# A change to a kernel

A Trainium2 kernel in raw Bass. Each change is traced through the code before it is run; then its result is given, and at the end why.

## The inputs

From the reference program:

~~~python
D_MODEL = 1024
BATCH = 1
SEQ = 512
DEPTH = 1
GRID_W = 64
CTX_LEN = 256
EPS = 1e-6
MLA_HEADS = 8
MLA_NOPE = 64
MLA_ROPE = 32
MLA_V_HEAD = 64
MLA_Q_LORA = 384
MLA_KV_LORA = 256
MLA_WIDTH = MLA_HEADS * MLA_V_HEAD
MLA_SCALE = (MLA_NOPE + MLA_ROPE) ** -0.5
ROPE_AXIS_DIM = MLA_ROPE // 2
ROPE_THETA = 10000.0
Q_BLOCK = 128
GLA_HEADS = 4
GLA_HEAD_K = 128
GLA_HEAD_V = 128
GLA_KEY = GLA_HEADS * GLA_HEAD_K
GLA_VALUE = GLA_HEADS * GLA_HEAD_V
GLA_QSCALE = GLA_HEAD_K ** -0.5
GATE_RANK = 16
GATE_NORM = 16.0
GLA_CHUNK = 64
D_FF = 2816
CONV_W = 3
IN_SPLITS = (MLA_Q_LORA, MLA_KV_LORA, MLA_ROPE, GLA_KEY, GLA_KEY, GLA_VALUE, GLA_VALUE, 2 * GATE_RANK, 2 * D_MODEL)
IN_COLS = sum(IN_SPLITS)
DEPTH_2 = 4
N_MIXERS = 3
N_A = (DEPTH_2 + 2) // 3
N_B = (DEPTH_2 + 1) // 3
N_C = DEPTH_2 // 3
D_RNN = 1280
A_HEADS = 16
A_HEAD_DIM = D_RNN // A_HEADS
A_CONV = 4
LRU_C = 8.0
D_SGU = D_MODEL
SGU_CHUNK = 128
SGU_GROUPS = 8
SGU_GROUP_DIM = D_SGU // SGU_GROUPS
C_CONV = 3
def setup_inputs(seed=0):
    out = dict(first_inputs(seed))
    for name, value in second_inputs(seed + 1).items():
        if name != "x":
            out[name + "_2"] = value
    return out
def setup_inputs(seed=0):
    import zlib
    import numpy as np
    out = dict(_drawn_inputs(seed))
    spreads = {}
    factors = {'b_ada': 2.752,
     'norm1_g': 3.047,
     'q_norm_g': 8.0,
     'kv_norm_g': 7.597,
     'gla_b_decay': 6.361,
     'gla_norm_g': 6.332,
     'conv_b': 39.556,
     'a_gate_a_b_2': 3.757,
     'norm2_g': 7.045}
    for name, (base, spread) in spreads.items():
        noise = np.random.default_rng([zlib.crc32(name.encode()), seed]).standard_normal(out[name].shape)
        drawn = base * np.exp(spread * noise) if base else spread * noise
        out[name] = jnp.asarray(drawn.astype(out[name].dtype))
    for name, factor in factors.items():
        out[name] = (out[name] * factor).astype(out[name].dtype)
    return out
~~~

## The kernel

This version passes the check below. Parts that the changes do not touch are left out, as marked.

~~~python
from contextlib import ExitStack
import numpy as np
import concourse.bass as bass
from concourse import mybir
F32 = mybir.dt.float32
F32R = mybir.dt.float32r
ALU = mybir.AluOpType
ACT = mybir.ActivationFunctionType
AX = mybir.AxisListType
P = 128
D = 1024
KT = D // P
T = 512
C = 256
TC = T + C
# ... lines 16 to 18 left out
SLOTS = 4
BANKS = 4
TP = 8
LAYERS = 4
RT = 1280 // P
# ... lines 24 to 30 left out
def own(gate, i):
    return ("own", (gate, i), None)
# ... lines 33 to 47 left out
QL, KVL = 384 // P, 256 // P
HEADS, NOPE, ROPE = 8, 64, 32
QK = NOPE + ROPE
MLA_SCALE = float(QK) ** -0.5
GH = 4
# ... lines 53 to 58 left out
GRID_W, GRID_H = 64, T // 64
ADA_SLOTS = 4
# ... lines 61 to 66 left out
OUT_AHEAD = OUT_Q + QL
AHEAD = [("q", 0), ("r", 0), ("r", 1)]
OUT_MISC = OUT_AHEAD + len(AHEAD)
# ... lines 70 to 72 left out
OUT_KVNORM = OUT_QNORM + 1
GLA_STEPS = 2 * GH
def gla_outputs():
    at, n = {part: OUT_AHEAD + i for i, part in enumerate(AHEAD)}, OUT_KVNORM + 2
    for name, i, count in gla_order():
        at[name, i] = n
# ... lines 79 to 121 left out
class Turn:
# ... lines 123 to 126 left out
    def value(self, count, per_turn=None):
        if self.it is None:
            return count
        return self.it * (self.rate if per_turn is None else per_turn) + count
def build(nc, io, names, upto=None, start_x=False):
    n_panels = io["weights"].shape[0]
    with ExitStack() as whole:
        def sem(name):
# ... lines 135 to 140 stand in the diff
        w_raw = sb("w_raw", [P, SLOTS, TP * P])
        w_hi = sb("w_hi", [P, SLOTS, TP * P], F32R)
        w_lo = sb("w_lo", [P, SLOTS, TP * P], F32R)
        table = sb("table", [P, names["width"]])
# ... lines 145 to 147 left out
        square = norms[:, 0:2, :]
# ... lines 149 to 152 left out
        def col(name, i=0):
            return table[:, names[name] + i:names[name] + i + 1]
# ... lines 155 to 168 left out
                cnv_hi=([P, KT, T], F32R), cnv_lo=([P, KT, T], F32R))
        M = memory
        acc = whole.enter_context(nc.psum_tensor("acc", [P, BANKS, T], F32))
        stat = whole.enter_context(nc.psum_tensor("stat", [P, T], F32))
# ... lines 173 to 178 stand in the diff
        out_taken = [sem(f"out_taken{b}") for b in range(BANKS)]
        const_in = sem("const_in")
        x_in = sem("x_in")
        squared = sem("squared")
# ... lines 183 to 242 left out
            first_out["mix", layer] = n
            n += (A_OUTS, B_OUTS, C_OUTS)[layer % 3]
            first_out["mlp", layer] = n
            n += M_OUTS
# ... lines 247 to 252 stand in the diff
            return acc[:, o % BANKS, :]
        def scan_input(half, i):
            if half == 0:
                return M["rec_u"][:, i, :]
# ... lines 257 to 259 left out
        def wait_made(eng, o, turn=None):
            eng.wait_ge(out_made, turn.value(o + 1) if turn else o + 1)
        def wait_taken(eng, o, turn=None):
            v = o // BANKS + 1
            eng.wait_ge(out_taken[o % BANKS], turn.value(v, turn.rate // BANKS) if turn else v)
# ... lines 265 to 282 left out
            if part in GATE_SIDE:
                return [side[:, 0, :], side[:, 1, :], stat[:, :], side[:, 2, :]][GATE_SIDE.index(part)]
            return bank(gate_out(inst, half, part))
        def wait_gate_made(eng, inst, half, part):
            if part in GATE_SIDE:
# ... lines 288 to 293 stand in the diff
            else:
                wait_taken(eng, gate_out(inst, half, ("x", i)))
        with ExitStack() as first:
            def fb(name, shape, dt=F32):
                return first.enter_context(nc.sbuf_tensor(name, shape, dt))
# ... lines 299 to 303 left out
            rope = fb("rope", [P, T])
# ... lines 305 to 309 left out
            with nc.sbuf_tensor("ada", [P, ADA_SLOTS, D], F32) as ada:
# ... lines 311 to 313 left out
            with ExitStack() as part:
                def fa(name, shape, dt=F32):
                    return part.enter_context(nc.sbuf_tensor(name, shape, dt))
                with ExitStack() as norm_part:
                    xc = norm_part.enter_context(nc.sbuf_tensor("xc", [P, KT, C], F32))
                    with nc.sbuf_tensor("ada_n", [P, 2, D], F32) as ada_n:
                        pass
                    norm_part.enter_context(nc.sbuf_tensor("ada_n_room", [P, 2, D], F32))
                    cvec = norm_part.enter_context(nc.sbuf_tensor("cvec", [P, D], F32))
                    norm_part.enter_context(nc.sbuf_tensor("mod_room", [P, D], F32))
                    mod_rows = norm_part.enter_context(nc.sbuf_tensor("mod_rows", [P, D], F32))
                    ada_more = norm_part.enter_context(nc.sbuf_tensor("ada_more", [P, ADA_FIRST - 2 - ADA_SLOTS, D], F32))
                with nc.sbuf_tensor("low_square", [P, QL * T + KVL * TC], F32) as low_square:
                    pass
                zb = fa("zb", [P, TC])
                ln = fa("ln", [P, TC])
                b_cum = fa("b_cum", [P, TC])
                kd = fa("kd", [P, TC])
                qe = fa("qe", [P, T])
                ke = fa("ke", [P, T])
                kd_tok = fa("kd_tok", [P, KB, P])
                a_t = fa("a_t", [P, 4, P])
# ... lines 336 to 349 stand in the diff
                gr = fa("gr", [P, 2, T])
                chunk_decay = fa("chunk_decay", [P, 2, NCH])
            with ExitStack() as part:
                om_hi = fa("om_hi", [P, 4, T], F32R)
                om_lo = fa("om_lo", [P, 4, T], F32R)
                with ExitStack() as att:
                    def ft(name, shape, dt=F32):
                        return att.enter_context(nc.sbuf_tensor(name, shape, dt))
                    q_t = ft("q_t", [P, HEADS, T])
                    k_t = ft("k_t", [P, HEADS, TC])
                    v_mla = ft("v_mla", [P, KB, T])
                    with nc.sbuf_tensor("kv_hi", [P, KVL, TC], F32R) as kv_hi:
# ... lines 362 to 369 left out
            main.close()
            with ExitStack() as part:
                ff_hi = fa("ff_hi", [P, 2, 8, T], F32R)
                ff_lo = fa("ff_lo", [P, 2, 8, T], F32R)
                ff_conv = fa("ff_conv", [P, 2, T])
# ... lines 375 to 381 stand in the diff
               [(x_blocks[:, 12:16, :], norm_blocks[:, 0:2, :]), (norm_blocks[:, 2:6, :], norm_blocks[:, 6:8, :])]]
        def p_block(group, head, b):
            return p_t[group % 2][head][b // 4][:, b % 4, :]
        o_norm = square_sum
        key_spread = norms[:, 3:5, :].rearrange("p n t -> p (n t)")
        q_rope = [square[:, 0, :], rstd]
        kv_lo = om_lo[:, :, :].rearrange("p k t -> p (k t)")[:, 0:KVL * TC].rearrange("p (k t) -> p k t", k=KVL)
        tail = [t[:, :, :].rearrange("p k c -> p (k c)") for t in (hc_hi, hc_lo)]
        zq_hi = [tail[0][:, 3 * T:4 * T], tail[1][:, 0:T], tail[1][:, T:2 * T]]
        zq_lo = [tail[1][:, 2 * T:3 * T], tail[1][:, 3 * T:4 * T], zq_tail[:, :]]
        ada_slot = [ada[:, s, :] for s in range(ADA_SLOTS)]
        ada_slot += [ada_more[:, s, :] for s in range(ADA_FIRST - 2 - ADA_SLOTS)] + [ada_n[:, s, :] for s in range(2)]
# ... lines 394 to 399 stand in the diff
        vec_in = sem("vec_in")
        silu_made = sem("silu_made")
        ada_sums = sem("ada_sums")
        ada_kept = sem("ada_kept")
# ... lines 404 to 427 left out
        lr_hi = sem("lr_hi")
        lr_lo = sem("lr_lo")
        rope_in = sem("rope_in")
# ... lines 431 to 472 left out
        def first_block_sp(sp, load_panel):
            def load_ada(m):
# ... lines 475 to 479 left out
                sp.dma_start(ada_slot[slot], io["ada"][m]).then_inc(ada_in[slot], 16)
            sp.dma_start(x[:, 0:KT // 2, :], io["x"][:, 0:KT // 2, :]).then_inc(x_in, 16)
# ... lines 482 to 487 left out
            sp.dma_start(xc[:, :, :], io["ctx"]).then_inc(ctx_in, 16)
            sp.dma_start(cvec[:, :], io["cvec"]).then_inc(vec_in, 16)
            for n in range(2, SLOTS):
                load_panel(sp, n, n)
            for n in range(SLOTS, 2 * SLOTS):
                sp.wait_ge(panel_made, n - SLOTS + 1)
                load_panel(sp, n % SLOTS, n)
            for i, m in enumerate(range(ADA_FIRST, 6 * KT)):
                load_ada(m)
                if i % 4 == 3:
                    n = 2 * SLOTS + i // 4
                    sp.wait_ge(panel_made, n - SLOTS + 1)
                    load_panel(sp, n % SLOTS, n)
        def first_block_pe(pe, turn, next_tile, mm, begin_out, project, tile, norm_sum, skip_to_panel):
# ... lines 502 to 528 left out
            def first_two():
                a, b = begin_out(), begin_out()
                pe.wait_ge(panel_made, 1)
                for k in range(KT + SECOND_LAG):
# ... lines 533 to 541 left out
                    if j == 0:
                        pe.wait_ge(panel_made, 2)
                    if j >= 0:
                        cols = slice(P * j, P * j + P)
                        ins = mm(b, w_hi[:, 1, cols], h_hi[:, j, :], j == 0, False)
                        if j == KT - 1:
                            ins.then_inc(panel_used, 1)
# ... lines 549 to 565 left out
            for k in range(KT):
                pe.wait_ge(squared, KT + k + 1)
                pe.matmul(stat[:, 0:C], ones[:, :], ctx_squares[:, k, :], start=(k == 0), stop=(k == KT - 1)).then_inc(summed, 1)
# ... lines 569 to 575 left out
            for k in range(KT):
                if k % 2 == 0:
                    slot, _ = next_tile()
                    tile[0] += TP - 1
                cols = slice(T * (k % 2), T * (k % 2) + T)
                for tb in range(KB):
                    hi, lo = (h_hi, h_lo) if tb < 4 else (hc_hi, hc_lo)
# ... lines 583 to 591 left out
            def token_sums(tiles, n, at):
                out = begin_out()
                for b in range(n):
                    for k in range(tiles):
                        ins = pe.matmul(out[:, P * b:P * b + P], low_square[:, at(k, b):at(k, b) + P], ones[:, :],
                                        start=(k == 0), stop=(k == tiles - 1))
                ins.then_inc(out_made, 1)
            token_sums(QL, 4, lambda k, b: T * k + P * b)
            token_sums(KVL, 4, lambda k, b: QL * T + TC * k + P * b)
            token_sums(KVL, KB - 4, lambda k, b: QL * T + TC * k + T + P * b)
            def gla_part(name, i):
                assert turn.out == OUT_GLA[name, i]
                if name == "k":
                    both(h_parts, hc_parts, T, C)
                if name in ("q", "r"):
# ... lines 607 to 619 stand in the diff
                    if i == 0:
                        pe.wait_ge(small_in, 16)
                    for b0, b1 in ((0, 4), (4, KB)):
                        out = begin_out()
                        for b in range(b0, b1):
# ... lines 625 to 656 left out
                if name == "spread":
                    pe.wait_ge(head_diag, i + 1)
                    out = begin_out()
                    pe.matmul(out[:, :], ones[:, :], square[:, i % 2, :], start=True, stop=True).then_inc(out_made, 1)
# ... lines 661 to 696 left out
            for pair in range(HEADS // 2):
                both([(kv_hi[:, k, 0:T], kv_lo[:, k, 0:T]) for k in range(KVL)],
                     [(kv_hi[:, k, T:TC], kv_lo[:, k, T:TC]) for k in range(KVL)], T, C,
                     (lambda k: pe.wait_ge(lr_lo, QL + k + 1)) if pair == 0 else None)
            slot, _ = next_tile()
# ... lines 702 to 726 left out
            def values(group, blocks):
                pair, half = group // 2, group % 2
                if blocks[0] == 0:
                    pe.wait_ge(turned_taken, GROUP * (group + 1))
                    if group == 0:
                        wait_taken(pe, OUT_V + KB - 1)
                        pe.wait_ge(gla_y, GH)
                    if half == 0 and pair >= 2:
                        pe.wait_ge(om_lo_made, pair - 1)
                for b in blocks:
                    for head in range(2):
                        rows = slice(64 * head, 64 * head + 64)
# ... lines 739 to 788 left out
        def first_block_act(act, feed):
# ... lines 790 to 793 left out
            def link(ins):
                steps[0] += 1
                ins.then_inc(act_chain, 1)
                act.wait_ge(act_chain, steps[0])
            act.dma_start(c_cols[:, :, :], io["c_cols"]).then_inc(c_in, 16)
            act.dma_start(x[:, KT // 2:, :], io["x"][:, KT // 2:, :]).then_inc(x_in, 16)
            act.dma_start(identity[:, :], io["identity"]).then_inc(small_in, 16)
            act.dma_start(rope[:, :], io["rope"]).then_inc(mix_in, 16)
# ... lines 802 to 805 left out
            def sq(k, norm, src):
# ... lines 807 to 809 left out
                act.activation(squares(norm, k), src[:, k, 0:w], ACT.Square).then_inc(squared, 1)
            def root_of(norm):
# ... lines 812 to 820 left out
                act.activation(root[:, 0:w], stat[:, 0:w], ACT.Sqrt, bias=col("eps"), scale=1.0 / D).then_inc(root_made, 1)
            def modulated(n0, src, hi):
                for k in range(KT):
                    act.wait_ge(n_scaled_made, n0 + k + 1)
                    act.activation(hi[:, k, :], src[:, k, :], ACT.Copy).then_inc(h_hi_made, 1)
# ... lines 826 to 829 left out
            act.activation(mod_rows[:, 0:T], ada_rows, ACT.Copy).then_inc(ada_kept, 1)
            act.wait_ge(rstd_made, 1)
            for k in range(KT):
                act.wait_ge(n_scaled_made, k + 1)
                act.activation(h_hi[:, k, :], x[:, k, :], ACT.Copy).then_inc(h_hi_made, 1)
# ... lines 835 to 837 left out
            def take(o, out, func=ACT.Copy, width=T, **kw):
                wait_made(act, o)
                act.activation(out, bank(o)[:, 0:width], func, **kw).then_inc(out_taken[o % BANKS], 1)
            def take_root(o, out, n, count):
                wait_made(act, o)
                act.activation(out, bank(o)[:, 0:P * n:P], ACT.Sqrt, bias=col("eps"), scale=1.0 / count).then_inc(out_taken[o % BANKS], 1)
            def gla_take(name, h):
# ... lines 845 to 855 left out
                if name == "r":
                    if h >= 2:
                        act.wait_ge(gla_y, h - 1)
                    take(o, gr[:, h % 2, :], func=ACT.Silu)
            root_of(1)
            for m in range(2):
                take(OUT_Q + m, z_q[:, m, :])
            act.wait_ge(vec_in, 16)
            act.activation(cvec[:, :], cvec[:, :], ACT.Silu).then_inc(silu_made, 1)
            modulated(KT, xc, hc_hi)
# ... lines 866 to 875 stand in the diff
            for o in [*range(OUT_Q, OUT_AHEAD), *range(OUT_KV, OUT_GV)]:
                wait_taken(act, o)
            for k in range(QL):
                act.activation(low_square[:, T * k:T * k + T], z_q[:, k, :], ACT.Square)
            for k in range(KVL):
                at = QL * T + TC * k
                ins = act.activation(low_square[:, at:at + TC], z_kv[:, k, :], ACT.Square)
            ins.then_inc(lr_sq, 1)
            for tb in range(4):
                take(OUT_GV + tb, v_tok[:, tb, :])
# ... lines 886 to 889 left out
            def gate_logs(u):
# ... lines 891 to 899 left out
                act.activation(ln[:, :], ln[:, :], ACT.Ln, bias=col("one")).then_inc(gla_ln, 1)
# ... lines 901 to 914 left out
            def head_square(h):
# ... lines 916 to 918 left out
                act.activation(square[:, h % 2, :], side[:, h % 2, :], ACT.Square).then_inc(gla_sq, 1)
# ... lines 920 to 932 left out
            def head_output_high(h):
                act.wait_ge(gla_y, h + 1)
                act.activation(og_hi[:, h, :], o_norm[:, :], ACT.Copy).then_inc(og_hi_made, 1)
# ... lines 936 to 941 left out
            for u in range(GLA_STEPS):
# ... lines 943 to 961 left out
                if u == GLA_STEPS - 3:
                    for k in range(QL):
                        act.activation(zq_hi[k], z_q[:, k, :], ACT.Copy, scale=col("q_norm", k)).then_inc(lr_hi, 1)
# ... lines 965 to 967 left out
            act.dma_start(rope_q[:, :, :], io["rope_q"]).then_inc(rope_in, 16)
# ... lines 969 to 973 left out
            for k in range(KVL):
                act.activation(kv_hi[:, k, :], z_kv[:, k, :], ACT.Copy).then_inc(lr_hi, 1)
# ... lines 976 to 979 left out
            for pair in range(HEADS // 2):
# ... lines 981 to 985 left out
                act.activation(q_t[0:64, 2 * pair + 1, :], bank(o)[64:P, :], ACT.Copy).then_inc(out_taken[o % BANKS], 1)
            for pair in range(HEADS // 2):
# ... lines 988 to 990 left out
                act.activation(k_t[0:64, 2 * pair + 1, 0:T], bank(o)[64:P, :], ACT.Copy).then_inc(out_taken[o % BANKS], 1)
# ... lines 992 to 994 left out
            def exps(u):
# ... lines 996 to 999 left out
                for i, (c0, c1) in enumerate(((0, T), (T, TC))):
                    act.activation(prob[:, u % 2, c0:c1], bank(o + i)[:, 0:c1 - c0], ACT.Exp, scale=score_scale[:, 0, qb:qb + 1],
                                   bias=att_stat[:, u % 2, 1:2], accum_out=att_stat[:, u % 2, 2 + i:3 + i])\
                       .then_inc(out_taken[(o + i) % BANKS], 1)
            def pair_high(pair):
                act.wait_ge(att_o, pair + 1)
                act.activation(om_hi[:, pair, :], side[:, pair % 2, :], ACT.Copy).then_inc(om_hi_made, 1)
            exps(0)
            for u in range(UNITS):
# ... lines 1009 to 1016 left out
                act.activation(high_blocks[:, :, cols], stat[:, 0:2 * P].rearrange("p (b q) -> p b q", b=2),
                               ACT.Copy).then_inc(turned_taken, 1)
            pair_high(HEADS // 2 - 1)
            for k in range(KT):
                act.dma_start(x[:, k, :], io["x"][:, k, :]).then_inc(x_in, 16)
# ... lines 1022 to 1024 left out
            act.activation(rec_cl[:, 1, :], rec_cl[:, 0, :], ACT.Ln, bias=col("one")).then_inc(rec_cl_ln, 1)
            for m in range(KT):
# ... lines 1027 to 1032 left out
                act.activation(mg_hi[:, m, :], gate_m[:, m % 2, :], ACT.Copy).then_inc(mg_hi_made, 1)
# ... lines 1034 to 1037 left out
            for k in range(KT):
                act.wait_ge(n_scaled_made, 2 * KT + k + 1)
                act.activation(h_hi[:, k, :], spare_bank[k % 2], ACT.Identity, bias=mod[:, 3 * KT + k, 0:1]).then_inc(h_hi_made, 1)
            def high(group, i):
                j = FF1_GROUPS[group][i]
                wait_taken(act, out_ff_up(group) + 2 * i + 1)
                act.activation(ff_hi[:, group % 2, i, :], spare_bank[j % 2], ACT.Copy).then_inc(ff_hi_made, 1)
# ... lines 1045 to 1054 left out
            for k in range(KT):
                wait_taken(act, o + k)
                act.wait_ge(summed, KT * NORM0 + k - 1)
                act.activation(spare_bank[k % 2], x[:, k, :], ACT.Square, scale=col("final1", k)).then_inc(squared, 1)
# ... lines 1059 to 1064 left out
                act.activation(h_hi[:, k, :], x[:, k, :], ACT.Copy, scale=gain2[:, KT + k:KT + k + 1]).then_inc(h_hi_made, 1)
        last_of = [slice(CHUNK - 1, CHUNK), slice(0, 1)]
        def first_block_dve(dve, feed, feed_low):
            steps = [0]
            def link(ins):
                steps[0] += 1
                ins.then_inc(dve_chain, 1)
                dve.wait_ge(dve_chain, steps[0])
            def take(ins, o):
                ins.then_inc(out_taken[o % BANKS], 1)
                wait_taken(dve, o)
            def own(ins, s, count):
                ins.then_inc(s, 1)
                dve.wait_ge(s, count)
# ... lines 1079 to 1095 left out
            def modulated(n0, src, hi, lo, s):
                for k in range(KT + 1):
# ... lines 1098 to 1100 left out
                    if k:
                        dve.wait_ge(h_hi_made, n0 + k)
                        dve.tensor_tensor(lo[:, k - 1, :], src[:, k - 1, :], hi[:, k - 1, :].bitcast(F32),
                                          ALU.subtract).then_inc(h_lo_made, 1)
# ... lines 1105 to 1111 left out
            def gains(s):
                dve.wait_ge(ada_turned, 1)
                at = names["b_ada"]
# ... lines 1115 to 1130 left out
            modulated(KT, xc, hc_hi, hc_lo, 1)
            dve.wait_ge(silu_made, 2)
            dve.wait_ge(h_lo_made, 2 * KT)
            for m in range(ADA_FIRST, ADA_FIRST + KT):
                ada_product(m)
# ... lines 1136 to 1149 stand in the diff
            link(dve.tensor_tensor(mod[:, ADA_FIRST:, 0], products[:, ADA_FIRST:, 0],
                                   table[:, names["b_ada"] + ADA_FIRST:names["b_ada"] + 6 * KT], ALU.add))
            own(dve.scalar_tensor_tensor(out=gain2[:, 0:KT], in0=mod[:, 4 * KT:5 * KT, 0], scalar=1.0,
                                         in1=table[:, names["norm2"]:names["norm2"] + KT], op0=ALU.add, op1=ALU.mult),
                gains_made, 3)
            own(dve.tensor_tensor(gain2[:, KT:2 * KT], table[:, names["final1"]:names["final1"] + KT],
# ... lines 1156 to 1271 left out
            for k in range(KVL):
                dve.wait_ge(lr_hi, QL + k + 1)
# ... lines 1274 to 1353 left out
            for k in range(KT + 1):
# ... lines 1355 to 1359 left out
                if k:
                    dve.wait_ge(h_hi_made, 2 * KT + k)
                    dve.scalar_tensor_tensor(out=h_lo[:, k - 1, :], in0=spare_bank[(k - 1) % 2], scalar=mod[:, 3 * KT + k - 1, 0:1],
                                             in1=h_hi[:, k - 1, :].bitcast(F32), op0=ALU.add, op1=ALU.subtract).then_inc(h_lo_made, 1)
            def grid(ap):
                return ap.rearrange("p (r c) -> p r c", r=GRID_H)
            def convolved(o, j):
                src, conv = grid(bank(o)), grid(ff_conv[:, j % 2, :])
# ... lines 1368 to 1370 left out
                for tap in around:
                    r, c = tap // 3 - 1, tap % 3 - 1
                    r0, r1, c0, c1 = max(0, -r), GRID_H - max(0, r), max(0, -c), GRID_W - max(0, c)
# ... lines 1374 to 1388 left out
            def up(group):
                first, n = out_ff_up(group), len(FF1_GROUPS[group])
# ... lines 1391 to 1399 left out
            def both_sums(k):
# ... lines 1401 to 1415 left out
                dve.scalar_tensor_tensor(out=h_lo[:, k, :], in0=x[:, k, :], scalar=gain2[:, KT + k:KT + k + 1],
                                         in1=h_hi[:, k, :].bitcast(F32), op0=ALU.mult, op1=ALU.subtract).then_inc(h_lo_made, 1)
# ... lines 1418 to 1429 left out
        def load_panel(eng, slot, panel):
            eng.dma_start(w_raw[:, slot, :], io["weights"][panel].rearrange("p t c -> p (t c)")).then_inc(raw_in[slot], 16)
        block = whole.enter_context(nc.Block())
        @block.sync
        def _(sp):
            sp.dma_start(table[:, :], io["table"]).then_inc(const_in, 16)
            sp.dma_start(ones[:, :], io["ones"]).then_inc(const_in, 16)
            sp.dma_start(sgu_mask[:, :], io["sgu_mask"]).then_inc(const_in, 16)
            if start_x:
                for k in range(KT):
                    sp.dma_start(x[:, k, :], io["x"][:, k, :]).then_inc(x_in, 16)
# ... lines 1441 to 1447 left out
            with sp.Fori(0, turns) as it:
                for slot in range(SLOTS):
                    sp.wait_ge(panel_made, it * SLOTS + (lead - SLOTS + slot + 1))
                    load_panel(sp, slot, it * SLOTS + (lead + slot))
            for n in range(lead + SLOTS * turns, n_panels):
                sp.wait_ge(panel_made, n - SLOTS + 1)
                load_panel(sp, n % SLOTS, n)
            for k in range(KT):
                sp.wait_ge(scaled, k + 1)
                sp.dma_start(io["out"][:, k, :], x[:, k, :]).then_inc(result_out, 16)
            sp.wait_ge(result_out, 16 * KT)
        @block.gpsimd
        def _(pool):
            half = TP * P // 2
            def high(slot):
                pool.tensor_scalar(w_hi[:, slot, 0:half], w_raw[:, slot, 0:half], 1.0, 1.0, ALU.mult, ALU.mult)
# ... lines 1464 to 1478 stand in the diff
            for n in range(SLOTS - 1):
                low_then_high(n, n + 1, 16, None)
            first = SLOTS - 1
            turns = (n_panels - 1 - first) // SLOTS
            with pool.Fori(0, turns) as it:
                for j in range(SLOTS):
                    low_then_high((first + j) % SLOTS, it * SLOTS + (first + j + 1), it * 16 + 32, it * SLOTS + (j + 1))
            for n in range(first + SLOTS * turns, n_panels):
# ... lines 1487 to 1489 left out
        def _(pe):
# ... lines 1491 to 1494 left out
            def next_tile():
# ... lines 1496 to 1498 left out
                if t % TP == 0:
                    pe.wait_ge(panel_made, turn.value(t // TP + 1))
                    pending[0] = t >= TP
                return slot, slice(P * (t % TP), P * (t % TP) + P)
            def mm(out, lhs, rhs, start, stop, group=False):
                ins = pe.matmul(out, lhs, rhs, start=start, stop=stop, skip_group_check=group)
                if pending[0]:
                    ins.then_inc(panel_used, 1)
# ... lines 1507 to 1511 left out
            def begin_out():
                o = turn.out
                turn.out += 1
                if o >= BANKS:
                    v = o // BANKS
                    pe.wait_ge(out_taken[o % BANKS], turn.value(v, turn.rate // BANKS))
# ... lines 1518 to 1530 left out
            def down_in_two(parts, ready):
                outs = []
                for ks in (range(0, HALF), range(HALF, len(parts))):
                    for i in range(BANKS):
# ... lines 1535 to 1537 left out
                        for k in ks:
# ... lines 1539 to 1541 left out
                            hi, lo = parts[k]
# ... lines 1543 to 1558 left out
            def recurrent(inst, norm):
# ... lines 1560 to 1570 left out
                def gate_products(half):
# ... lines 1572 to 1585 left out
                    for kind, a, b in GATE_STEPS:
                        slot, cols = next_tile()
                        if kind == "own":
# ... lines 1589 to 1592 left out
                            hi, lo = rec[m]
# ... lines 1594 to 1609 left out
                for half in range(2):
                    for m in range(HALF):
# ... lines 1612 to 1615 left out
                        if half == 0 and m == 0:
                            norm_sum(norm)
                            if inst == 0:
                                pe.wait_ge(own_summed, KT)
                                pe.matmul(side[:, 0, :], ones[:, :], square[:, 0, :], start=True, stop=True).then_inc(own_stat, 1)
# ... lines 1621 to 1626 left out
            def spatial(norm):
                for half in range(2):
                    outs = []
                    for k in range(KT):
                        if k % 2 == 0:
                            slot, _ = next_tile()
# ... lines 1633 to 1708 left out
        def _(act):
            def feed(k, norm, gain, x_ready, h_free):
# ... lines 1711 to 1714 left out
                if gain is not None:
                    if k == 0 and h_free:
                        wait_made(act, h_free - 1)
                    act.activation(h_hi[:, k, :], x[:, k, :], ACT.Copy, scale=col(*gain_at(gain, k))).then_inc(h_hi_made, 1)
# ... lines 1719 to 1724 left out
            def recurrent(inst, layer, norm):
                o = first_out["mix", layer]
                cl = first = RT * inst
                def conv_high(m):
                    act.wait_ge(rec_conv, RT * inst + m + 1)
                    act.activation(conv_bank(inst, m), M["rec_x"][:, m, :], ACT.Copy)
                    act.activation(M["rec_hi"][:, m, :], M["rec_x"][:, m, :], ACT.Copy).then_inc(rec_hi_made, 1)
                def gates(half):
                    for part in GATE_TAKEN:
# ... lines 1734 to 1736 left out
                        if gate == "x":
                            act.activation(out, out, ACT.Sigmoid, bias=col("a_gate_x_b", RT * inst + m)).then_inc(rec_ig, 1)
# ... lines 1739 to 1742 left out
                        else:
                            ins.then_inc(out_taken[gate_out(inst, half, part) % BANKS], 1)
# ... lines 1745 to 1765 left out
                def roots(half, part):
                    for i in part:
                        act.wait_ge(rec_ratio, first + HALF * half + i + 1)
# ... lines 1769 to 1881 left out
        def _(dve):
# ... lines 1883 to 1909 left out
            def recurrent(inst, layer, norm):
                o = first_out["mix", layer]
                norm_rstd(norm)
                first = RT * inst
# ... lines 1914 to 2047 left out
            def spatial(layer, norm):
# ... lines 2049 to 2063 left out
                for kind, g in SPATIAL_ORDER:
                    if kind == "u":
                        wait_made(dve, o)
                        dve.tensor_tensor(M["sgu_u"][:, g, :], bank(o), rstd[:, :], ALU.mult).then_inc(out_taken[o % BANKS], 1)
# ... lines 2068 to 2077 left out
                    ins.then_inc(out_taken[o % BANKS], 1)
# ... lines 2079 to 2086 left out
            def short_conv(layer, norm):
# ... lines 2088 to 2091 left out
                for m in range(KT):
# ... lines 2093 to 2097 left out
                    dve.tensor_tensor(g, bank(o), rstd[:, :], ALU.mult).then_inc(out_taken[o % BANKS], 1)
                    taken(o)
                    wait_made(dve, o + 1)
                    dve.tensor_tensor(xv, bank(o + 1), rstd[:, :], ALU.mult).then_inc(out_taken[(o + 1) % BANKS], 1)
# ... lines 2102 to 2107 left out
                    for j in range(1, C_TAPS):
                        dve.wait_ge(cnv_step, n0 + 1 + j)
                        dve.scalar_tensor_tensor(out=c, in0=p[:, j:j + T], scalar=w[j], in1=c,
                                                 op0=ALU.mult, op1=ALU.add).then_inc(cnv_step, 1)
                    wait_made(dve, o + 2)
                    dve.tensor_tensor(b, bank(o + 2), rstd[:, :], ALU.mult).then_inc(out_taken[(o + 2) % BANKS], 1)
# ... lines 2114 to 2121 left out
            def hidden(o, j, half, made, turn=None):
# ... lines 2123 to 2125 left out
                dve.scalar_tensor_tensor(out=M["relu"][:, o % 4, :], in0=bank(o), scalar=0.0, in1=rstd[:, :],
                                         op0=ALU.max, op1=ALU.mult).then_inc(out_taken[o % BANKS], 1)
                dve.wait_ge(hid_hi_made, turn.value(made + 1) if turn else made + 1)
                if turn is None:
                    hi, lo = M["hid_hi"][:, half, j, :], M["hid_lo"][:, half, j, :]
                else:
                    hi, lo = (M[n][:, half, bass.ds(turn.it * SLOTS + j, 1), :].rearrange("p a t -> p (a t)")
# ... lines 2133 to 2197 left out
def gate_part(gate_w, m, k):
    tile = np.zeros((P, P), gate_w.dtype)
    for h in range(gate_w.shape[0]):
        r0, r1 = max(80 * h, P * k), min(80 * h + 80, P * k + P)
        c0, c1 = max(80 * h, P * m), min(80 * h + 80, P * m + P)
# ... lines 2203 to 2264 left out
def second_constants(g):
    w_s, bias = g["b_w_s_2"][0], g["b_s_bias_2"][0]
# ... lines 2267 to 2272 left out
def input_columns(w_in):
    sizes = {"q": 384, "kv": 256, "rope": ROPE, "gq": 512, "gk": 512, "gv": 512, "gr": 512, "glow": 32, "gates": 2 * D}
    out, at = {}, 0
# ... lines 2276 to 2293 left out
    out.append(packed(np.concatenate([panels_by_column(uq, 0, QL, m) for m in range(HEADS)])))
    ukv = g["w_ukv"][0].reshape(KVL * P, HEADS, 2, 64)
    uk, uv = (ukv[:, :, i].reshape(KVL * P, HEADS * 64) for i in range(2))
    out.append(packed(np.concatenate([panels_by_column(uk, 0, KVL, m) for m in range(HEADS // 2)])))
# ... lines 2298 to 2300 left out
        out.append(packed(np.concatenate([panels_by_column(g[n][0], 0, 4, m) for n in ("w_br_mla", "w_br_gla")])))
# ... lines 2302 to 2315 left out
def ada_tile(w, m):
    if m < ADA_FIRST:
        pair, group = m // ADA_GROUPS, m % ADA_GROUPS
        part = w[2 * P * pair:2 * P * (pair + 1), T * group:T * (group + 1)]
        return part.reshape(2, P, T).transpose(1, 0, 2).reshape(P, D)
    return w[:, P * m:P * m + P].T
def first_constants(g):
    t = np.arange(T)
    inv_freq = (10000.0 ** (-np.arange(0, 16, 2, dtype=np.float32) / 16)).astype(np.float32)
    place = [(t // GRID_W).astype(np.float32), (t % GRID_W).astype(np.float32)]
    rope = np.zeros((P, T), np.float32)
    for r in range(ROPE):
        angle = place[r // 16] * inv_freq[r % 8]
        rope[64 + r] = np.cos(angle)
# ... lines 2330 to 2344 stand in the diff
        "ada": np.stack([ada_tile(np.asarray(g["w_ada"][0]), m) for m in range(6 * KT)]),
        "c_cols": np.stack([g["c"][0].reshape(KT, P).T, np.asarray(g["c_ctx"]).reshape(KT, P).T] + 30 * [np.zeros((P, KT), np.float32)], 2),
    }
def kernel(**inputs):
    import concourse.bacc as bacc
    from concourse.bass_utils import run_bass_kernel_spmd
    g = {name: np.asarray(a) for name, a in inputs.items()}
# ... lines 2352 to 2362 left out
    io = {name: nc.dram_tensor(f"in_{name}", a.shape, F32, kind="ExternalInput").ap() for name, a in data.items()}
    io["out"] = nc.dram_tensor("out", (P, KT, T), F32, kind="ExternalOutput").ap()
# ... lines 2365 to 2368 left out
~~~

## The check

Each version is built for the chip and then run in the instruction-level simulator with its race detector on. The run must end, and the outputs must be finite and agree with the reference within bounds. A version can fail by a data race, a semaphore race, a deadlock, NaN or inf, wrong values, a read of memory that it has not written, or a refusal by the build. The simulator fills memory that was never written with NaN and refuses most reads of bytes that still belong to an earlier tile. The race detector takes semaphore waits and drains, with what follows from them, as order. Queue order serves between TensorE's matmuls and transposes, except in the row-tile case below; on another engine it does not order a compute instruction's write after an earlier compute instruction's read, whatever the distance. It also counts as data races, when nothing orders them, two engines on one PSUM bank and 32-partition quadrant, reads included; two matmuls from different row tiles of one tiling mode into one bank and quadrant; and two Pool instructions in which different Q7 cores both read or both write the same 16 partitions, the cores being counted from each operand's start partition. A wait on an engine's compute instruction covers its earlier compute instructions. Most reads of SBUF or PSUM bytes last written under another tensor's name are refused, padding included.

## Change 1, to the kernel above

~~~diff
--- before.py
+++ after.py
@@ -135,6 +135,8 @@
             return whole.enter_context(nc.semaphore(name))
         def sb(name, shape, dt=F32):
             return whole.enter_context(nc.sbuf_tensor(name, shape, dt))
+        with nc.sbuf_tensor("x_head", [P, KT * T - 2 * GH * P], F32), nc.sbuf_tensor("decay_w", [96, 2, GH * P], F32R) as decay_w:
+            pass
         x = sb("x", [P, KT, T])
         h_hi = sb("h_hi", [P, KT, T], F32R)
         h_lo = sb("h_lo", [P, KT, T], F32R)
@@ -173,6 +175,7 @@
         side = whole.enter_context(nc.psum_tensor("side", [P, 3, T], F32))
         raw_in = [sem(f"raw_in{s}") for s in range(SLOTS)]
         hi_made = sem("hi_made")
+        slot_free = sem("slot_free")
         panel_made = sem("panel_made")
         panel_used = sem("panel_used")
         out_made = sem("out_made")
@@ -247,6 +250,8 @@
         last_norm = n
         CONSTS = 48
         NORM0 = 0 if start_x else FIRST_NORMS
+        EARLY, LATE = slice(0, T // 2), slice(T // 2, T)
+        SPLIT = KT - SLOTS
         PE_NORMS = 0 if start_x else 2
         H_SKIP = 0
         def bank(o):
@@ -288,6 +293,19 @@
                 eng.wait_ge(rec_side_made, len(GATE_SIDE) * (2 * inst + half) + GATE_SIDE.index(part) + 1)
             else:
                 wait_made(eng, gate_out(inst, half, part))
+        def half_of_panel(pe, first, i, cols, out, parts, ready=None):
+            if cols == EARLY:
+                pe.wait_ge(panel_made, first + i + 1)
+            for k, (hi, lo) in enumerate(parts):
+                slot, at = (first + i) % SLOTS, slice(P * k, P * k + P)
+                if ready:
+                    ready(k)
+                ins = pe.matmul(out, w_hi[:, slot, at], hi[:, cols], start=(k == 0), stop=False)
+                if k == 0 and (cols == EARLY) == (i == 0):
+                    ins.then_inc(panel_used, 1)
+                pe.matmul(out, w_hi[:, slot, at], lo[:, cols], start=False, stop=False)
+                ins = pe.matmul(out, w_lo[:, slot, at], hi[:, cols], start=False, stop=(k == TP - 1))
+            return ins
         def wait_inner(eng, inst, half, i):
             if i < X_SIDE:
                 eng.wait_ge(rec_inner, X_SIDE * (2 * inst + half) + i + 1)
@@ -336,14 +354,12 @@
                 state = fa("state", [P, T // CHUNK, P])
                 hc_hi = fa("hc_hi", [P, KT, C], F32R)
                 hc_lo = fa("hc_lo", [P, KT, C], F32R)
-                glow = fa("glow", [64, TC])
+                glow_f = fa("glow_f", [3 * ROPE, TC], F32R)
                 v_tok = fa("v_tok", [P, KB, GH * P])
                 gk = fa("gk", [P, 2, TC])
-                with nc.sbuf_tensor("zq_tail", [P, T], F32R) as zq_tail:
+                with nc.sbuf_tensor("zq_tail", [P, T], F32R) as zq_tail, nc.sbuf_tensor("rope_q", [P, 2, T], F32) as rope_q:
                     pass
-                decay_w = fa("decay_w", [P, GH * P])
-                with nc.sbuf_tensor("rope_q", [P, 2, T], F32) as rope_q:
-                    pass
+                glow_b = fa("glow_b", [3 * ROPE, TC], F32R)
                 intra_mask = fa("intra_mask", [P, 2, P])
                 reset = fa("reset", [P, TC + 1])
                 gq = fa("gq", [P, 2, T])
@@ -375,7 +391,9 @@
         x_flat = x[:, :, :].rearrange("p k t -> p (k t)")
         z_kv = x_flat[:, 0:KVL * TC].rearrange("p (k t) -> p k t", k=KVL)
         z_q = x_flat[:, KVL * TC:KVL * TC + QL * T].rearrange("p (k t) -> p k t", k=QL)
-        k_rope = x_flat[64:96, KVL * TC + QL * T:KVL * TC + QL * T + TC]
+        k_rope = x_flat[96:P, KVL * TC + QL * T:KVL * TC + QL * T + TC]
+        decay_raw = gk[0:96, :, 0:GH * P]
+        glow = [(glow_f, slice(0, 32), slice(32, 64)), (glow_b, slice(32, 64), slice(0, 32))]
         x_blocks = x_flat.rearrange("p (b q) -> p b q", q=C)
         norm_blocks = norms[:, 0:4, :].rearrange("p n (b q) -> p (n b) q", q=C)
         p_t = [[(x_blocks[:, 0:4, :], x_blocks[:, 4:6, :]), (x_blocks[:, 6:10, :], x_blocks[:, 10:12, :])],
@@ -394,6 +412,9 @@
         ada_in = [sem(f"ada_in{s}") for s in range(ADA_FIRST)]
         ada_used = sem("ada_used")
         ctx_in = sem("ctx_in")
+        decay_hi_made = sem("decay_hi_made")
+        decay_lo_made = sem("decay_lo_made")
+        glow_hi_made = sem("glow_hi_made")
         small_in = sem("small_in")
         mix_in = sem("mix_in")
         c_in = sem("c_in")
@@ -607,13 +628,12 @@
                     project(h_parts)
                 if name == "gate":
                     h, d = i // 2, i % 2
-                    rows = slice(32 * d, 32 * d + 17)
                     if i == 0:
                         wait_taken(pe, OUT_MISC + 1)
-                        pe.wait_ge(mix_in, 64)
+                        pe.wait_ge(decay_lo_made, 1)
                     for c0, c1 in ((0, T), (T, TC)):
                         out = begin_out()
-                        pe.matmul(out[:, 0:c1 - c0], decay_w[rows, P * h:P * h + P], glow[rows, c0:c1], start=True,
+                        pe.matmul(out[:, 0:c1 - c0], decay_w[:, d, P * h:P * h + P], glow[d][0][:, c0:c1], start=True,
                                   stop=True).then_inc(out_made, 1)
                 if name == "turned":
                     pe.wait_ge(gla_kd, i + 1)
@@ -866,10 +886,19 @@
             take(OUT_Q + 2, z_q[:, 2, :])
             for name, h in AHEAD:
                 gla_take(name, h)
-            act.dma_start(decay_w[0:64, :], io["decay_w"]).then_inc(mix_in, 16)
+            act.dma_start(decay_raw, io["decay_w"]).then_inc(mix_in, 16)
             act.dma_start(intra_mask[:, :, :], io["intra_mask"]).then_inc(mix_in, 16)
             act.dma_start(reset[:, :], io["reset"]).then_inc(mix_in, 16)
+            act.wait_ge(mix_in, 64)
+            act.activation(decay_w[:, :, :], decay_raw, ACT.Copy).then_inc(decay_hi_made, 1)
             act.wait_ge(h_lo_made, 2 * KT)
+            for o, c0, c1 in ((OUT_MISC, 0, T), (OUT_MISC + 1, T, TC)):
+                wait_made(act, o)
+                for d, (tile, hi, _) in enumerate(glow):
+                    rows = slice(32 * d, 32 * d + 32)
+                    for to in (hi, slice(64, 96)):
+                        ins = act.activation(tile[to, c0:c1], bank(o)[rows, 0:c1 - c0], ACT.Identity, bias=col("glow_one")[rows, :])
+                ins.then_inc(glow_hi_made, 1)
             for m in range(KVL):
                 take(OUT_KV + 2 * m, z_kv[:, m, 0:T])
                 take(OUT_KV + 2 * m + 1, z_kv[:, m, T:TC], width=C)
@@ -1136,14 +1165,24 @@
             dve.wait_ge(mix_in, 64)
             wait_made(dve, OUT_MISC)
             lat, con = bank(OUT_MISC), bank(OUT_MISC + 1)
-            link(dve.tensor_scalar(glow[:, 0:T], lat[0:64, :], col("glow_one")[0:64, :], None, ALU.add))
-            link(dve.tensor_tensor(square[64:96, 1, :], lat[96:P, :], rope[96:P, :], ALU.mult))
-            take(dve.tensor_tensor(k_rope[:, 0:T], lat[64:96, :], rope[64:96, :], ALU.mult), OUT_MISC)
-            link(dve.tensor_tensor(k_rope[:, 0:T], k_rope[:, 0:T], square[64:96, 1, :], ALU.add))
+            def glow_low(src, c0, c1):
+                for d, (tile, hi, lo) in enumerate(glow):
+                    rows = slice(32 * d, 32 * d + 32)
+                    ins = dve.scalar_tensor_tensor(out=tile[lo, c0:c1], in0=src[rows, 0:c1 - c0], scalar=col("glow_one")[rows, :],
+                                                   in1=tile[hi, c0:c1].bitcast(F32), op0=ALU.add, op1=ALU.subtract)
+                return ins
+            dve.wait_ge(decay_hi_made, 1)
+            dve.tensor_tensor(decay_w[64:96, :, :], decay_raw[64:96, :, :], decay_w[64:96, :, :].bitcast(F32),
+                              ALU.subtract).then_inc(decay_lo_made, 1)
+            link(dve.tensor_tensor(square[96:P, 1, :], lat[96:P, :], rope[96:P, :], ALU.mult))
+            link(dve.tensor_tensor(k_rope[:, 0:T], lat[64:96, :], rope[64:96, :], ALU.mult))
+            link(dve.tensor_tensor(k_rope[:, 0:T], k_rope[:, 0:T], square[96:P, 1, :], ALU.add))
+            dve.wait_ge(glow_hi_made, 1)
+            take(glow_low(lat, 0, T), OUT_MISC)
             wait_made(dve, OUT_MISC + 1)
             link(dve.tensor_copy(k_rope[:, T:TC], con[64:96, 0:C]))
-            own(dve.tensor_scalar(glow[:, T:TC], con[0:64, 0:C], col("glow_one")[0:64, :], None, ALU.add),
-                out_taken[(OUT_MISC + 1) % BANKS], 1)
+            dve.wait_ge(glow_hi_made, 2)
+            take(glow_low(con, T, TC), OUT_MISC + 1)
             for m in range(ADA_FIRST + KT, 6 * KT):
                 ada_product(m)
             dve.wait_ge(ada_used, made[0])
@@ -1464,15 +1503,15 @@
                 pool.tensor_scalar(w_hi[:, slot, half:], w_raw[:, slot, half:], 1.0, 1.0, ALU.mult, ALU.mult).then_inc(hi_made, 1)
             def low_then_high(slot, made, landed, used):
                 after = (slot + 1) % SLOTS
-                if landed is not None:
-                    pool.wait_ge(raw_in[after], landed)
-                if used is not None:
-                    pool.wait_ge(panel_used, used)
                 pool.wait_ge(hi_made, made)
                 pool.tensor_tensor(w_lo[:, slot, 0:half], w_raw[:, slot, 0:half], w_hi[:, slot, 0:half].bitcast(F32), ALU.subtract)
                 pool.tensor_tensor(w_lo[:, slot, half:], w_raw[:, slot, half:], w_hi[:, slot, half:].bitcast(F32),
                                    ALU.subtract).then_inc(panel_made, 1)
                 if landed is not None:
+                    pool.wait_ge(raw_in[after], landed)
+                    if used is not None:
+                        pool.wait_ge(panel_used, used)
+                    pool.sem_inc(slot_free, 1)
                     high(after)
             pool.wait_ge(raw_in[0], 16)
             high(0)
@@ -2330,15 +2369,15 @@
         rope[96 + r] = np.sin(angle) * (-1 if r % 16 < 8 else 1)
     s, c = np.arange(P)[:, None], np.arange(P)[None, :]
     same = s // CHUNK == c // CHUNK
-    decay_w = np.zeros((64, GH * P), g["gla_w_decay"].dtype)
+    decay_w = np.zeros((3, 32, 2, GH * P), g["gla_w_decay"].dtype)
     for d in range(2):
-        decay_w[32 * d:32 * d + 16] = g["gla_w_decay"][0, d]
-        decay_w[32 * d + 16] = np.asarray(g["gla_b_decay"])[0, d].reshape(-1)
+        decay_w[:, 0:16, d] = g["gla_w_decay"][0, d]
+        decay_w[:, 16, d] = np.asarray(g["gla_b_decay"])[0, d].reshape(-1)
     tiles = lambda a: np.asarray(a).T.reshape(KT, P, -1).transpose(1, 0, 2)
     return {
         "x": tiles(g["x"][0]), "ctx": tiles(g["ctx"][0]),
         "identity": np.eye(P, dtype=np.float32), "rope": rope,
-        "rope_q": np.stack([np.tile(rope[r:r + ROPE], (4, 1)) for r in (64, 96)], 1), "decay_w": decay_w,
+        "rope_q": np.stack([np.tile(rope[r:r + ROPE], (4, 1)) for r in (64, 96)], 1), "decay_w": decay_w.reshape(96, 2, GH * P),
         "intra_mask": np.stack([same & (s <= c), same & (s >= c)], 1).astype(np.float32),
         "reset": np.broadcast_to(np.isin(np.arange(TC + 1), [*range(0, T + 1, CHUNK), TC], invert=True).astype(np.float32), (P, TC + 1)),
         "cvec": np.broadcast_to(g["c"][0][None], (P, D)),
~~~

### Trace

1. The hunks, in order.
   - Allocation: `x_head` (3072 floats) and `decay_w` [96,2,512] F32R are opened and closed before `x`.
   - Semaphores: `slot_free`, `decay_hi_made`, `decay_lo_made`, `glow_hi_made`.
   - Names `EARLY`, `LATE`, `SPLIT` and helper `half_of_panel`.
   - `glow` becomes `glow_f` and `glow_b`, [96,768] F32R. The old `decay_w` goes, and `rope_q` is opened together with `zq_tail`.
   - `k_rope` moves to partitions 96:128; `decay_raw` aliases `gk`.
   - PE gate: K=96 F32R operands, waiting on `decay_lo_made`.
   - ACT: decay DMA and high copy, then eight glow copies.
   - DVE: decay low part, glow low parts, k_rope on new rows.
   - Pool: waits moved after the low part, plus a `sem_inc`.
   - Host: `decay_w` as (96,2,512).

2. `decay_w` placement. `x_head` covers floats 0..3071, so `decay_w` covers 3072..4095 of `x`, that is x[:,6:8], partitions 0..95. `k_rope` starts at 2*768+3*512 = 3072 and ends at 3840, on partitions 96..127. They share columns but no partition. `z_q` ends at 3072, so it is clear.

3. Can ACT's write of `decay_w` meet a pending read of x[:,6:8]? The high copy follows `take(OUT_Q + m, ...)`, which waits on `out_made`. Those outputs contract over all eight k tiles of h_hi and h_lo, so PE has waited for the high copies and DVE's low parts, the last reads of these x tiles on ACT and DVE before this write. Closed by `wait_made(act, o)`.

4. Layout of `part`, in floats from its base. zb to kd end at 3072, qe and ke 4096, kd_tok 4864, a_t 5376, state 6400, hc_hi 8448, hc_lo 10496, glow_f 11264, v_tok 14336, gk 15872.
   - `zq_tail` is 15872..16384. Both tensors of the one `with` are open together, so `rope_q` is 16384..17408. Both keep their old addresses.
   - `glow_b` is 15872..16640, intra_mask ends at 16896, reset at 17665, and gq, gr and chunk_decay move up by 256 floats.
   - Growth is 1 KiB in this part only; the total cannot be formed.

5. Overwriting `glow_b`. `zq_tail` covers its first 512 columns, where the old `decay_w` lay. Old `decay_w` was read by both column chunks of every gate, step 7 included; `glow_b` is read by odd gates through step 7. The final reader is the same matmul pair, so the order needed is the one already needed. The unseen writes to `zq_lo[2]` gain no later reader to respect. `rope_q` covers columns 512..767, and its DMA is issued after the loop in which ACT reads the gate outputs.

6. Shifted reset, gq and gr against `kv_hi` (17408..18944). Reset formerly reached float 17408 as well, so an order after the last reset read already existed. The overlap with gr shrinks. What lies beyond `kv_hi` is left out.

7. Earlier contents under gk, glow_f and glow_b are `ada_more` slots. Could a later ada load reuse them? hc_hi and hc_lo cover 6400..10496, through part of ada_more slot 3, and are written before products 16..23. `ada_more` is therefore not the ring for those loads, and the four-slot `ada` fits `ADA_SLOTS = 4`. Its first loads feed the modulation, which precedes every h tile and so every take. No new race.

8. `decay_raw` lifetime. ACT DMAs it, waits `mix_in` 64 (four DMAs, full count) and copies it; DVE waits `decay_hi_made` 1, then reads rows 64:96. The gk take must come later. DVE's `take(glow_low(lat, 0, T), OUT_MISC)` follows the read of `decay_raw`, and the kv output four places after OUT_MISC cannot begin until that count arrives. ACT takes it before any "k" output, so DVE's and ACT's reads are both ordered before the gk write.

9. PSUM bank sharing. ACT reads bank(OUT_MISC) rows 0:32 and 32:64 while DVE may read rows 96:128 and 64:96. The PSUM page says that different quadrants of one bank do not collide. DVE touches rows 0:64 only after `glow_hi_made` 1, which covers all four ACT copies of that bank. For bank(OUT_MISC + 1), DVE reads con[64:96] first and waits for 2 before rows 0:64. Disjoint again.

10. Quadrants of two SBUF inputs. In `glow_low`, in0 is PSUM. For d=0 the scalar rows are 0:32 and in1 is glow_f[0:32]; for d=1 they are 32:64 and glow_b[32:64]. They match, as the Vector page's error NCC_IBIR297 demands. The decay subtraction uses 64:96 twice, and the k_rope addition uses 96:128 twice. Starts are all multiples of 32.

11. Arithmetic. Decay rows are high, high, low. glow_f rows are high, low, high; glow_b rows are low, high, high. Each gives hi*Whi + lo*Whi + hi*Wlo. Host rows 0:16 hold the weight, row 16 the bias and 17:31 zero in each group, so extra finite glow rows contribute zero. `glow_one` is added in both the high copy and the low part. PE operands are both F32R with 96 partitions from 0.

12. PE's waits at gate 0. `wait_taken(pe, OUT_MISC + 1)` follows the last glow_low on DVE, which itself waited `glow_hi_made` 2; `decay_lo_made` 1 covers the low rows and, through DVE's wait, the high rows. Every byte read was last written under the right name. Dropping `mix_in` on PE is harmless: `decay_w` no longer arrives there by DMA.

13. `out_taken` for OUT_MISC+1: the wait is now the full per-bank count. The bank's previous output was taken before PE could begin this one, so no other increment can meet it.

14. Circular waits? ACT needs MISC and MISC+1 made; PE needs earlier banks, taken by ACT, and hc_lo, which DVE makes before its MISC stage. DVE then waits on ACT's decay copy and glow copies, none of which needs a DVE step later than `h_lo_made` 16. No cycle.

15. Pool. Trip it=0, j=0: low of panel 3 in slot 3 (`made` 4), then wait `raw_in[0]` 32 and `panel_used` 1, then high of panel 4 in slot 0, whose previous user is panel 0. A middle trip it=5, j=2: low of panel 25, then `panel_used` 23, meaning panel 22 is finished, before high of panel 26 in slot 2. Low of 26 comes after that same wait, so w_lo is guarded too. SP reloads w_raw after `panel_made`, which follows the low read. Tail: each non-final call keeps its waits; the call arguments are left out, but a call without `landed` writes no next slot. Nothing printed waits on `slot_free`, so its increment cannot race. `half_of_panel` has no printed caller.

16. `k_rope` readers are left out. They use the name, so they follow the move; whether one pairs it with an SBUF input in quadrant 2 cannot be seen. The producer side is consistent, with `square[96:P, 1, :]` moved alongside.

17. Weighing. No printed line gives a fault. The riskiest new access is ACT reading the misc banks beside DVE; it is closed by the quadrant split and `dve.wait_ge(glow_hi_made, 1)`. Next is `decay_w` inside `x`, closed by the output waits and the 96-partition boundary. Remaining doubt lies in the unseen `k_rope` readers and the semaphore total. The forecast is a pass.

Verdict before the run: it passes the check (chance of passing: 82 in 100).

### Result

The version passed the check.

## Why change 1 passed

A near version failed with a data race:

~~~text
RaceCondition: Single-core race (core 0)
WRITE(kv_hi) without proper synchronization with prior op WRITE(rope_q) that updates rope_in to 16, but this WRITE only waited on rope_in >= 0. The prior op is SDMA packets on HWDGE queue of Activation (qActDynamicHW) engines 0,1,2,3,4,5,6,7,8,9,10,11,12,13,14,15 (#7 on engine 0).
Prior Instruction I-13282 : ACT DMACopy wait:S[out_taken3]>=21 out=[dt.float32@rope_q_set:[[1024, 128], [1, 1024]]] in=[dt.float32@in_rope_q_set:[[1024, 128], [1, 1024]]] queue=qActDynamicHW mode=Copy oob_is_err=True cce_op=AluOpType.bypass single_packet=False ant_dge_precooked=True  update:S[rope_in]+=16
[cut]
~~~

From that version to this one:

~~~diff
--- before.py
+++ after.py
@@ -358,9 +358,7 @@
                 v_tok = fa("v_tok", [P, KB, GH * P])
                 gk = fa("gk", [P, 2, TC])
-                with nc.sbuf_tensor("zq_tail", [P, T], F32R) as zq_tail:
+                with nc.sbuf_tensor("zq_tail", [P, T], F32R) as zq_tail, nc.sbuf_tensor("rope_q", [P, 2, T], F32) as rope_q:
                     pass
                 glow_b = fa("glow_b", [3 * ROPE, TC], F32R)
-                with nc.sbuf_tensor("rope_q", [P, 2, T], F32) as rope_q:
-                    pass
                 intra_mask = fa("intra_mask", [P, 2, P])
                 reset = fa("reset", [P, TC + 1])
~~~

The fragile place is where `rope_q` sits. Before the change, `decay_w` kept floats 15872..16384 of the part, and `rope_q` opened after it at 16384..17408. In the next part `om_hi`, `om_lo`, `q_t`, `k_t` and `v_mla` take 2048+2048+4096+6144+3072 = 17408 floats, so `kv_hi` starts at 17408, exactly where `rope_q` ends.

The new `glow_b` takes 768 floats from 15872. The near version opened `rope_q` after it, at 16640..17664, so its last 256 floats, 1 KiB per partition, lay on the first 256 columns of `kv_hi`. ACT starts the `rope_q` DMA and later writes `kv_hi`. The message gives that pair: I-13282 updates `rope_in` to 16, and the `kv_hi` write had waited only on `rope_in >= 0`.

The deciding rule comes from the message: issuing the DMA does not order it before ACT's later write. The Trainium skill's DMA page agrees that the full completion semaphore is what shows landed data.

The passing line `with nc.sbuf_tensor("zq_tail", [P, T], F32R) as zq_tail, nc.sbuf_tensor("rope_q", [P, 2, T], F32) as rope_q:` keeps both tensors open together, before `glow_b`. `rope_q` therefore stays at 16384..17408 and needs no wait against `kv_hi`.

On a chip. No chip run of this version is shown, and a pass in the simulator leaves that open.

The trace in hindsight. The forecast was right. Step 4 decided it, placing `rope_q` at 16384..17408, and step 6 gave `kv_hi` as 17408..18944. The two ends were never compared, and step 17 named other accesses as the riskiest, so the margin of zero was found only in pieces. Step 5 on the unseen `zq_lo[2]` writes, step 8 on the later kv outputs and `gk` take, and step 16 on the `k_rope` readers rested partly on left-out lines. The pass settles, for the simulator, the doubts of step 17 about those readers and the semaphore total.

To carry over. When a tensor is inserted or resized among scoped SBUF allocations, recompute both ends of each short-lived buffer that a DMA fills. Compare them with the next scope's tensors, because a new overlap needs order after the DMA's completion, such as a wait on the DMA's full completion count.
